# A change to a kernel

A Trainium2 kernel in raw Bass for eight cores. Each change is traced through the code before it is run; then its result is given, and at the end why.

## The reference

~~~python
import math
import jax, jax.numpy as jnp
from jax import lax
import numpy as np
D_MODEL = 2048
BATCH = 4
SEQ = 2048
DEPTH = 1
DA_HEADS = 8
DA_HEAD_DIM = 64
D_ATTN = DA_HEADS * 2 * DA_HEAD_DIM
ROPE_THETA = 500000.0
ROT_DIM = DA_HEAD_DIM // 4
Q_BLOCK = 128
D_CONV = 1024
CONV_WIDTH = 31
NORM_EPS = 1e-6
SUBLN_EPS = 1e-5
LN_EPS = 1e-5
SPLITS = (D_ATTN, D_ATTN, D_ATTN, D_ATTN, 2 * D_CONV, D_CONV, D_MODEL, D_MODEL)
D_IN = D_ATTN * 4 + 2 * D_CONV + D_CONV + 2 * D_MODEL
kernel_name = 'hybrid_diffattn_conformer_gated_merge'
def lambda_init_fn(layer):
    return 0.8 - 0.6 * math.exp(-0.3 * layer)
def rms_norm(x, w, eps):
    xf = x.astype(jnp.float32)
    y = xf * lax.rsqrt(jnp.mean(xf * xf, axis=-1, keepdims=True) + eps)
    return (y * w.astype(jnp.float32)).astype(x.dtype)
def layer_norm(x, g, b, eps):
    xf = x.astype(jnp.float32)
    mu = jnp.mean(xf, axis=-1, keepdims=True)
    xc = xf - mu
    var = jnp.mean(xc * xc, axis=-1, keepdims=True)
    y = xc * lax.rsqrt(var + eps) * g.astype(jnp.float32) + b.astype(jnp.float32)
    return y.astype(x.dtype)
def partial_rotary(x, positions):
    half = ROT_DIM // 2
    inv_freq = ROPE_THETA ** (-jnp.arange(0, ROT_DIM, 2, dtype=jnp.float32) / ROT_DIM)
    ang = positions.astype(jnp.float32)[:, None] * inv_freq[None, :]
    cos = jnp.cos(ang)[None, :, None, None, :]
    sin = jnp.sin(ang)[None, :, None, None, :]
    xf = x.astype(jnp.float32)
    x1 = xf[..., :half]
    x2 = xf[..., half:ROT_DIM]
    r1 = (x1 * cos - x2 * sin).astype(x.dtype)
    r2 = (x2 * cos + x1 * sin).astype(x.dtype)
    return jnp.concatenate([r1, r2, x[..., ROT_DIM:]], axis=-1)
def diff_attention(q, k, v, lam):
    B, S, H, _, d = q.shape
    nb = S // Q_BLOCK
    scale = d ** -0.5
    qb = q.reshape(B, nb, Q_BLOCK, H, 2, d).transpose(1, 0, 2, 3, 4, 5)
    kpos = jnp.arange(S)
    neg = jnp.finfo(jnp.float32).min
    def block(args):
        qblk, i = args
        s = jnp.einsum('bqhcd,bkhcd->bhcqk', qblk, k,
                       preferred_element_type=jnp.float32) * scale
        qpos = i * Q_BLOCK + jnp.arange(Q_BLOCK)
        mask = qpos[:, None] >= kpos[None, :]
        s = jnp.where(mask, s, neg)
        p = jax.nn.softmax(s, axis=-1)
        a = p[:, :, 0] - lam * p[:, :, 1]
        return jnp.einsum('bhqk,bkhe->bqhe', a.astype(v.dtype), v)
    o = lax.map(block, (qb, jnp.arange(nb)))
    return o.transpose(1, 0, 2, 3, 4).reshape(B, S, H, 2 * d)
def causal_depthwise_conv(u, w, b):
    c = u.shape[-1]
    y = lax.conv_general_dilated(
        u, w[:, None, :].astype(u.dtype), window_strides=(1,),
        padding=[(CONV_WIDTH - 1, 0)], dimension_numbers=('NWC', 'WIO', 'NWC'),
        feature_group_count=c)
    return y + b.astype(u.dtype)
def setup_inputs(seed: int = 0) -> dict:
    key = jax.random.key(seed)
    ks = jax.random.split(key, 20)
    f32 = jnp.float32
    L = DEPTH
    def nrm(k, shape, scale):
        return jax.random.normal(k, shape, f32) * scale
    return {
        'x': jax.random.normal(ks[0], (BATCH, SEQ, D_MODEL), f32),
        'norm_pre_w': 1.0 + nrm(ks[1], (L, D_MODEL), 0.01),
        'w_in': nrm(ks[2], (L, D_MODEL, D_IN), D_MODEL ** -0.5),
        'lambda_q1': nrm(ks[3], (L, DA_HEAD_DIM), 0.1),
        'lambda_k1': nrm(ks[4], (L, DA_HEAD_DIM), 0.1),
        'lambda_q2': nrm(ks[5], (L, DA_HEAD_DIM), 0.1),
        'lambda_k2': nrm(ks[6], (L, DA_HEAD_DIM), 0.1),
        'subln_w': 1.0 + nrm(ks[7], (L, 2 * DA_HEAD_DIM), 0.01),
        'w_o_attn': nrm(ks[8], (L, D_ATTN, D_MODEL), D_ATTN ** -0.5),
        'b_glu': nrm(ks[9], (L, 2 * D_CONV), 0.01),
        'w_dw': nrm(ks[10], (L, CONV_WIDTH, D_CONV), CONV_WIDTH ** -0.5),
        'b_dw': nrm(ks[11], (L, D_CONV), 0.01),
        'ln_g': 1.0 + nrm(ks[12], (L, D_CONV), 0.01),
        'ln_b': nrm(ks[13], (L, D_CONV), 0.01),
        'w_pw2': nrm(ks[14], (L, D_CONV, D_MODEL), D_CONV ** -0.5),
        'b_pw2': nrm(ks[15], (L, D_MODEL), 0.01),
        'w_out': nrm(ks[16], (L, D_MODEL, D_MODEL), D_MODEL ** -0.5),
        'norm_post_w': 1.0 + nrm(ks[17], (L, D_MODEL), 0.01),
    }
def reference(x, norm_pre_w, w_in, lambda_q1, lambda_k1, lambda_q2, lambda_k2, subln_w,
              w_o_attn, b_glu, w_dw, b_dw, ln_g, ln_b, w_pw2, b_pw2, w_out, norm_post_w):
    B, S, _ = x.shape
    positions = jnp.arange(S)
    split_points = [int(p) for p in np.cumsum(SPLITS)[:-1]]
    for l in range(DEPTH):
        h = rms_norm(x, norm_pre_w[l], NORM_EPS)
        proj = h @ w_in[l]
        q, k, v, z_a, u_glu, z_c, ga, gc = jnp.split(proj, split_points, axis=-1)
        q = partial_rotary(q.reshape(B, S, DA_HEADS, 2, DA_HEAD_DIM), positions)
        k = partial_rotary(k.reshape(B, S, DA_HEADS, 2, DA_HEAD_DIM), positions)
        v = v.reshape(B, S, DA_HEADS, 2 * DA_HEAD_DIM)
        lam_init = lambda_init_fn(l)
        lam = (jnp.exp(jnp.sum(lambda_q1[l].astype(jnp.float32) * lambda_k1[l].astype(jnp.float32)))
               - jnp.exp(jnp.sum(lambda_q2[l].astype(jnp.float32) * lambda_k2[l].astype(jnp.float32)))
               + lam_init)
        o = diff_attention(q, k, v, lam)
        o = rms_norm(o, subln_w[l], SUBLN_EPS) * (1.0 - lam_init)
        o = o.reshape(B, S, D_ATTN) * jax.nn.silu(z_a)
        y_attn = o @ w_o_attn[l]
        u = u_glu + b_glu[l]
        u = u[..., :D_CONV] * jax.nn.sigmoid(u[..., D_CONV:])
        u = causal_depthwise_conv(u, w_dw[l], b_dw[l])
        u = layer_norm(u, ln_g[l], ln_b[l], LN_EPS)
        u = jax.nn.silu(u) * jax.nn.silu(z_c)
        y_conv = u @ w_pw2[l] + b_pw2[l]
        m = jax.nn.sigmoid(ga) * y_attn + jax.nn.sigmoid(gc) * y_conv
        out = m @ w_out[l]
        x = x + rms_norm(out, norm_post_w[l], NORM_EPS)
    return x
~~~

## The kernel

This version passes the check below. Parts that the changes do not touch are left out, as marked.

~~~python
import math
from contextlib import ExitStack
import numpy as np
import ml_dtypes
import concourse.bass as bass
import concourse.mybir as mybir
from concourse.bass_utils import run_bass_kernel_spmd
F32 = mybir.dt.float32
BF16 = mybir.dt.bfloat16
I32 = mybir.dt.int32
AF = mybir.ActivationFunctionType
ALU = mybir.AluOpType
AX = mybir.AxisListType
D = 2048
S = 2048
# ... lines 16 to 23 left out
class Trk:
    ENG = ('pe', 'act', 'dve', 'pool', 'sp')
# ... lines 26 to 37 left out
    def _wait(self, e, key, val):
        if self.seen[e].get(key, 0) >= val:
            return
        if key == e and val > self.cnt[e]:
            return
        self.seen[e][key] = val
        self.prog[e].append(('wait', key, val))
# ... lines 45 to 58 left out
    def _record(self, tok, reads, writes):
        for r in reads:
            lst = self.readers.setdefault(r, [])
            for i, (k, v) in enumerate(lst):
                if k == tok[0]:
                    lst[i] = (k, max(v, tok[1]))
                    break
            else:
                lst.append(tok)
        for w in writes:
            self.lastw[w] = tok
            self.readers[w] = []
    def op(self, e, fn, reads=(), writes=(), sig=True):
        self._deps(e, reads, writes)
        if sig:
            self.cnt[e] += 1
            tok = (e, self.cnt[e])
            if e == 'pe':
                self.pe_dirty = False
        else:
            tok = (e, self.cnt[e] + 1)
            if e == 'pe':
                self.pe_dirty = True
        self.prog[e].append(('op', fn, sig))
        self._record(tok, reads, writes)
        return tok
    def dma(self, e, out, in_, reads=(), writes=(), key=None):
        assert key is not None
        if key not in self.dsem:
            self.dsem[key] = self.es.enter_context(self.nc.semaphore("d%d" % len(self.dsem)))
        self._deps(e, reads, writes)
        self.dcnt[key] = self.dcnt.get(key, 0) + 16
        self.prog[e].append(('dma', (out, in_), key))
        tok = (key, self.dcnt[key])
        self._record(tok, reads, writes)
        return tok
    def handover(self, olds, news):
        best = {}
        for o in olds:
            tk = self.lastw.get(o)
            toks = list(self.readers.get(o, ()))
            if tk is not None:
                toks.append(tk)
# ... lines 102 to 147 left out
def emit(nc, half_d, progs):
# ... lines 149 to 156 left out
    with nc.Block() as block:
# ... lines 158 to 170 left out
        def _(eng):
            run('sp', eng)
# ... lines 173 to 184 left out
P_GLU, P_ZA, P_Q0, P_Q, P_K0, P_K, P_F = 0, 8, 12, 13, 16, 17, 28
# ... lines 186 to 189 left out
class Half:
    def __init__(self, half):
        self.half = half
        if half == 0:
# ... lines 194 to 198 left out
            self.fill = ((('v', 1), ('z', 0, 1)), (('v', 2), ('z', 2)), (('z', 3), ('v', 3), ('z', 4)), (('z', 5, 6, 7),))
        else:
# ... lines 201 to 205 left out
            self.fill = ((('v', 1), ('z', 0)), (('z', 1), ('v', 2)), (('z', 2, 3), ('v', 3)), (('z', 4, 5, 6, 7),))
# ... lines 207 to 213 left out
    def steps(self):
        out = []
        for si, (q0, nq) in enumerate(self.slots):
            t0 = self.first // 128 + q0
            lst = []
            if nq == 2:
                lst.append([(t0, 0, 256, 0, True), (t0 + 1, 128, 128, 256, True)])
                lst += [[(k, 0, 256, 0, False), (k + 1, 0, 256, 256, False)] for k in range(0, t0, 2)]
            else:
                r = t0 % 4
                ent = [(t0 - r + i, 0, 128, 128 * i, False) for i in range(r)] + [(t0, 0, 128, 128 * r, True)]
                lst.append(ent)
                lst += [[(k + i, 0, 128, 128 * i, False) for i in range(4)] for k in range(0, t0 - r, 4)]
            for n, ent in enumerate(lst):
                out.append((si, q0, nq, ent, n == 0, n == len(lst) - 1))
        return out
def build():
# ... lines 231 to 234 left out
    io = {"xf": dram("xf", [S * D], F32),
          "xr": dram("xr", [1152, D], F32),
          "wp": dram("wp", [44, 128, 4096], F32),
          "wop": dram("wop", [8, 128, 4096], F32),
# ... lines 239 to 245 left out
          "usc": dram("usc", [8, 128, 1184], BF16, kind="Internal"),
# ... lines 247 to 249 left out
    with es:
        ps = es.enter_context(nc.psum_tensor("ps", [128, 4096], F32))[:, :]
# ... lines 252 to 254 left out
        for half in range(2):
            with ExitStack() as mem:
                t = Trk(nc, es, sem, dsem)
                program(nc, t, Half(half), io, ps, mem)
                progs.append(t)
# ... lines 260 to 262 left out
    def __init__(self, base, at=0):
        self.base, self.at = base, at
# ... lines 265 to 275 left out
def program(nc, t, H, io, ps, mem):
    NO, NH, NU, NX, HALO, NT, NK = H.no, H.nh, H.nu, H.nx, H.halo, H.nt, H.nk
    XM, FM = max(n for _, n in H.xg), max(n for _, n in H.fg)
    NG = len(H.fg)
# ... lines 280 to 282 left out
    def sb(name, cols, dt):
        return mem.enter_context(nc.sbuf_tensor("%s%d" % (name, half), [128, cols], dt))[:, :]
    hTo_a = sb("hTo", 16 * NH, BF16)
    hTx_a = sb("hTx", 16 * NX, BF16) if NX else None
    wring = sb("wring", 16384, BF16)
    zoz_a = sb("zoz", NT * 1024, BF16)
    uT_a = sb("uT", 8 * NU, BF16)
# ... lines 290 to 295 left out
    hTo = hTo_a.rearrange("p (a n) -> p a n", a=16)
    hTx = hTx_a.rearrange("p (a n) -> p a n", a=16) if NX else None
# ... lines 298 to 326 left out
    def bank(b, n=512, off=0):
        return ps[:, 512 * b + off:512 * b + off + n]
# ... lines 329 to 332 left out
    Sx = m.f32(NX) if NX else None
    So_end = m.at
    u4 = m.bf(4 * NU).rearrange("p (j n) -> p j n", j=4)
# ... lines 336 to 338 left out
    dgx = [md.f32(128) for k in range(9)] if NX else []
    mq = Bump(r1, So_end)
    xsq = [mq.f32(4 * XM) for k in range(2)]
    m.at = max(m.at, mq.at)
# ... lines 343 to 350 left out
    xso = [m.f32(4 * 160).rearrange("p (a n) -> p a n", a=4) for k in range(4)] if NX else []
    Rx = Bump(r1, rx_at).f32(NX) if NX else None
# ... lines 353 to 378 left out
    if not NX:
# ... lines 380 to 385 left out
    if NX:
        m2 = Bump(hTx_a)
        ozT = m2.bf(8 * NO).rearrange("p (h n) -> p h n", h=8)
        wopb = [m2.bf(4096).rearrange("p (w a n) -> p w a n", w=2, a=8) for k in range(2)]
    else:
        ozT = m.bf(8 * NO).rearrange("p (h n) -> p h n", h=8)
        wopb = [b.bf(4096).rearrange("p (w a n) -> p w a n", w=2, a=8) for b in (m, mo)]
    mi = Bump(zoz_a)
    xs.append(mi.f32(4 * XM))
# ... lines 395 to 402 left out
    def load_panel(k, slot):
        dst = wring[:, 4096 * slot:4096 * (slot + 1)]
        for c in range(4):
            t.dma('pool', dst[:, 1024 * c:1024 * (c + 1)], io["wp"][k, :, 1024 * c:1024 * (c + 1)],
                  writes=[('W', slot, c)], key=('Wk', slot, c))
    loaded = set()
    def load_upto(k):
        for n in range(k + 1):
            if n < P_F and n not in loaded:
                loaded.add(n)
                load_panel(n, n % 4)
# ... lines 414 to 418 left out
    t.dma('act', cfs[:, 0:CF_N], io["cf"], writes=['cf'], key='cf')
    t.dma('act', cbs, io["cb"], writes=['cb'], key='cb')
# ... lines 421 to 452 left out
    def piece(base, c, n, q, k):
        at = (base + c) * D + 512 * n * q
        return io["xf"][at:at + 512 * n].rearrange("(p a n) -> p a n", p=128, a=4)
    def x_load(idx):
        g, q = divmod(idx, 4)
        c, n = H.xg[g]
        t.dma('sp', xs[idx % 8][:, :, 0:n], piece(0, c, n, q, idx), writes=[('xs', idx % 8)], key=('xs', idx % 8))
    def xt_load(idx):
        g, q = divmod(idx, 4)
        c, n = H.xtg[g]
        t.dma('sp', xso[idx % 4], piece(NH, c, n, q, idx), writes=[('xso', idx % 4)], key=('xso', idx % 4))
# ... lines 464 to 478 left out
    def own_half(idx):
        g, q = divmod(idx, 4)
        c, n = H.xg[g]
        x_half(xs[idx % 8][:, :, 0:n], ('xs', idx % 8), q, n, hTo[:, 4 * q:4 * q + 4, c:c + n], ('hTo', g, q))
# ... lines 483 to 500 left out
    def halo_copy():
        t.op('dve', lambda e: e.tensor_copy(out=hTx[:, :, NX - 32:NX], in_=hTo[:, :, 0:32]), reads=[('hTo', 0, q) for q in range(4)],
             writes=[('hTx', 7, q) for q in range(4)])
        t.op('dve', lambda e: e.tensor_copy(out=Sx[:, NX - 32:NX], in_=So[:, 0:32]), reads=[('So', 0)], writes=[('Sx', 7)])
    own_res = [('hTo', g, q) for g in range(3) for q in range(4)]
    oth_res = [('hTx', k, q) for k in range(8) for q in range(4)] if NX else []
    own_r = [('R1', g) for g in range(3)]
    def sum_cols(srcs, rd):
        for i, sv in enumerate(srcs):
            t.op('pe', lambda e, i=i, sv=sv: e.matmul(bank(6, 1, i), lhsT=sv, rhs=onesf[:, 0:1], start=True, stop=True),
                 reads=['onesf'] + rd, writes=[('ps', 6)], sig=(i == len(srcs) - 1))
# ... lines 512 to 514 left out
    def own_sums(g):
        sum_cols([So[:, c:c + 128] for c in tiles_of(g)], [('So', g)])
    def own_roots(g):
        rsqrt(rgrp[:, g, :], bank(6, 3), 3, 1024.0 / D, 1e-6, [('ps', 6)], [('rgrp', g)])
# ... lines 519 to 521 left out
    def own_factors(g):
        c0, n = H.xg[g]
        for i, c in enumerate(tiles_of(g)):
            t.op('pe', lambda e, i=i, c=c: e.matmul(bank(7, 128, c - c0), lhsT=onesf, rhs=dg[i], start=True, stop=True),
                 reads=['onesf', ('dg', i)], writes=[('ps', 7)])
        t.op('act', lambda e: e.activation(out=R1[:, c0:c0 + n], in_=bank(7, n), func=AF.Copy), reads=[('ps', 7)], writes=[('R1', g)])
    def own_cols():
        sum_cols([So[:, HALO + 128 * i:HALO + 128 * i + 128] for i in range(NT)], [('So', g) for g in range(3)])
        rsqrt(rcol[:, NX // 128:NK], bank(6, NT), NT, 1024.0 / D, 1e-6, [('ps', 6)], ['rcolo'])
    def oth_sums():
        sum_cols([Sx[:, 128 * i:128 * i + 128] for i in range(9)], [('Sx', k) for k in range(8)])
        rsqrt(rcol[:, 0:9], bank(6, 9), 9, 1024.0 / D, 1e-6, [('ps', 6)], ['rcolx'])
    def oth_factors():
        for i in range(9):
            t.op('dve', lambda e, i=i: e.tensor_scalar(out=dgx[i], in0=ident, scalar1=rcol[:, i:i + 1], scalar2=1024.0, op0=ALU.mult, op1=ALU.mult),
                 reads=['cb', 'rcolx'], writes=[('dgx', i)])
    def oth_spread():
        for g in range(3):
            b = 7 - g
            for i in range(3):
                t.op('pe', lambda e, i=i, g=g, b=b: e.matmul(bank(b, 128, 128 * i), lhsT=onesf, rhs=dgx[3 * g + i], start=True, stop=True),
                     reads=['onesf', ('dgx', 3 * g + i)], writes=[('ps', b)], sig=(i == 2))
            t.op('act', lambda e, g=g, b=b: e.activation(out=Rx[:, 384 * g:384 * g + 384], in_=bank(b, 384), func=AF.Copy),
                 reads=[('ps', b)], writes=[('Rx', g)])
    gbase = {}
    gcnt = [0, 0]
    def glu_mm(cc, g, base=None, quart=False, mid=None, spare=None):
        w, rw = panel(P_GLU + cc)
        c, n = H.xg[g]
        if base is None:
            base = 2 * (gcnt[0] % 2)
            gcnt[0] += 1
        gbase[cc, g] = base
        step = 4 if quart else 16
        for k, (d0, x) in enumerate((d0, x) for d0 in range(0, 16, step) for x in (1, 0)):
            for dc in range(d0, d0 + step):
                t.op('pe', lambda e, dc=dc, x=x: e.matmul(
                    bank(base + x, n), lhsT=w[:, dc, 128 * x:128 * x + 128], rhs=hTo[:, dc, c:c + n],
                    start=(dc == 0), stop=(dc == 15)), reads=[rw[dc // 4], ('hTo', g, dc // 4)], writes=[('ps', base + x)], sig=(dc == 15))
            if mid and k == (3 if quart else 0):
                mid()
            if spare and k in (1, 3, 5):
                spare()
    def glu_ev(cc, g):
        par = gcnt[1] % 2
        gcnt[1] += 1
        base = gbase[cc, g]
        c, n = H.xg[g]
        Rg = R1[:, c:c + n]
        tgv, tav = tg_b[par][:, 0:n], ta[par][:, 0:n]
        u0 = c + 32 - HALO
        t.op('dve', lambda e: e.tensor_tensor(out=tgv, in0=bank(base + 1, n), in1=Rg, op=ALU.mult),
             reads=[('ps', base + 1), ('R1', g)], writes=[('tg', par)])
        t.op('act', lambda e: e.activation(out=tgv, in_=tgv, func=AF.Sigmoid, bias=bglu[:, 8 + cc:9 + cc]),
             reads=[('tg', par), 'cf'], writes=[('tg', par)])
        t.op('dve', lambda e: e.tensor_tensor(out=tav, in0=bank(base, n), in1=Rg, op=ALU.mult),
             reads=[('ps', base), ('R1', g)], writes=[('ta', par)])
        t.op('dve', lambda e: e.scalar_tensor_tensor(out=uT[:, cc, u0:u0 + n], in0=tav, scalar=bglu[:, cc:cc + 1],
                                                     in1=tgv, op0=ALU.add, op1=ALU.mult),
             reads=[('ta', par), ('tg', par), 'cf'], writes=[('uT', cc, g)])
        if g == 2:
            t.dma('sp', io["usc"][cc, :, 0:NU], uT[:, cc, :], reads=[('uT', cc, k) for k in range(3)] + ['uT0'], writes=[('usc', cc)], key=('usc', cc))
# ... lines 584 to 590 stand in the diff
        t.op('dve', lambda e: e.tensor_tensor(
            out=wdg[cc % 2], in0=p32.unsqueeze(1).to_broadcast([128, 32, 32]),
            in1=w4v[:, cc, :].unsqueeze(2).to_broadcast([128, 32, 32]), op=ALU.mult),
            reads=['cb', 'cw'], writes=[('wdg', cc % 2)])
    ccnt = [0]
    def conv(cc):
        rd = [('wdg', cc % 2)] + [('u4', i) for i in range(4)]
        for th, (c, n) in enumerate(H.fg):
            b = 4 + ccnt[0] % 2
            ccnt[0] += 1
            for q in range(8):
                for j in range(4):
                    t.op('pe', lambda e, q=q, j=j, c=c, n=n, b=b: e.matmul(
                        ps[32 * j:32 * j + 32, 512 * b:512 * b + n], lhsT=wdg[cc % 2][:, j * 8 + q, :],
                        rhs=u4[:, j, c + 1 + 4 * q:c + 1 + 4 * q + n], start=(q == 0), stop=(q == 7)),
                        reads=rd, writes=[('ps', b)], sig=(q == 7 and j == 3))
            hc = slice(c, c + n)
            yv = ysq[:, 0:n]
            t.op('act', lambda e, b=b, hc=hc, n=n: e.activation(out=yT[:, cc, hc], in_=bank(b, n), func=AF.Identity, bias=bdw[:, cc:cc + 1]),
                 reads=[('ps', b), 'cf'], writes=[('yT', cc, th)])
            if cc == 0:
                t.op('act', lambda e, hc=hc: e.activation(out=s2[:, hc], in_=yT[:, cc, hc], func=AF.Square),
                     reads=[('yT', cc, th)], writes=[('s2', th)])
            else:
                t.op('act', lambda e, hc=hc, yv=yv: e.activation(out=yv, in_=yT[:, cc, hc], func=AF.Square),
                     reads=[('yT', cc, th)], writes=['ysq'])
                a0, an = (yT[:, 0, hc], ('yT', 0, th)) if cc == 1 else (s1[:, hc], ('s1', th))
                t.op('dve', lambda e, hc=hc, a0=a0: e.tensor_tensor(out=s1[:, hc], in0=a0, in1=yT[:, cc, hc], op=ALU.add),
                     reads=[an, ('yT', cc, th)], writes=[('s1', th)])
                t.op('dve', lambda e, hc=hc, yv=yv: e.tensor_tensor(out=s2[:, hc], in0=s2[:, hc], in1=yv, op=ALU.add),
                     reads=[('s2', th), 'ysq'], writes=[('s2', th)])
    all_s1 = [('s1', g) for g in range(NG)]
    all_s2 = [('s2', g) for g in range(NG)]
    def stats():
        for k, sv, nm in ((0, s1, 's1'), (1, s2, 's2')):
            for th, (c, n) in enumerate(H.fg):
                b = 2 + NG * k + th
                t.op('pe', lambda e, b=b, sv=sv, c=c, n=n: e.matmul(bank(b, n), lhsT=onesf, rhs=sv[:, c:c + n], start=True, stop=True),
                     reads=['onesf', (nm, th)], writes=[('ps', b)])
        def banks(b):
            return ps[:, 512 * b:512 * (b + NG)].rearrange("p (g n) -> p g n", g=NG)[:, :, 0:FM]
        def grp(v):
            return v.rearrange("p (g n) -> p g n", g=NG)
        t.op('act', lambda e: e.activation(out=grp(s1), in_=banks(2), func=AF.Copy), reads=[('ps', 2 + k) for k in range(NG)], writes=all_s1)
        t.op('dve', lambda e: e.tensor_tensor(out=s2, in0=s1, in1=s1, op=ALU.mult), reads=all_s1, writes=all_s2)
        t.op('dve', lambda e: e.tensor_tensor(out=grp(s2), in0=banks(2 + NG), in1=grp(s2), op=ALU.subtract),
             reads=[('ps', 2 + NG + k) for k in range(NG)] + all_s2, writes=all_s2)
        t.op('act', lambda e: e.activation(out=s2, in_=s2, func=AF.Sqrt, bias=eps5), reads=all_s2 + ['eps5'], writes=all_s2)
    def stats_end():
        t.op('dve', lambda e: e.reciprocal(out=s2, in_=s2), reads=all_s2, writes=all_s2)
    def ln_epi(cc):
        yn = [('yT', cc, g) for g in range(NG)]
        t.op('dve', lambda e: e.tensor_tensor(out=yT[:, cc, :], in0=yT[:, cc, :], in1=s1, op=ALU.subtract), reads=yn + all_s1, writes=yn)
        t.op('dve', lambda e: e.tensor_tensor(out=yT[:, cc, :], in0=yT[:, cc, :], in1=s2, op=ALU.mult), reads=yn + all_s2, writes=yn)
        t.op('act', lambda e: e.activation(out=uT[:, cc, 32:NU], in_=yT[:, cc, :], func=AF.Silu, scale=lng[:, cc:cc + 1], bias=lnb[:, cc:cc + 1]),
             reads=yn + ['cf'], writes=[('uT', cc, g) for g in range(3)] + [('u2T', cc, g) for g in range(NG)])
    class Banks:
        def __init__(self, ids):
            self.ids, self.n = ids, 0
        def take(self):
            self.n += 1
            return self.ids[(self.n - 1) % len(self.ids)]
    def tok_tile(kt):
        if kt < NX // 128:
            return (lambda dc: hTx[:, dc, 128 * kt:128 * kt + 128]), oth_res
        c = HALO + 128 * kt - NX
        return (lambda dc: hTo[:, dc, c:c + 128]), own_res
    def proj_chunks(pk, tiles, box, banks, evac):
        def pc(c):
# ... lines 660 to 665 left out
            for dc in range(8 * (c % 2), 8 * (c % 2) + 8):
                t.op('pe', lambda e, dc=dc: e.matmul(bank(b, 256, 256 * x), lhsT=get(dc), rhs=w[:, dc, :], start=(dc == 0), stop=(dc == 15)),
                     reads=[box['rw'][dc // 4]] + rd, writes=[('ps', b)], sig=(dc == 15 and x == len(tiles) - 1))
# ... lines 669 to 674 left out
    def za_unit(g, tiles, banks):
        def evac(b):
# ... lines 677 to 679 left out
            i0 = tiles[0] - NX // 128
            for x in range(k):
                t.op('act', lambda e, x=x: e.activation(out=zat[p][:, 256 * x:256 * x + 256], in_=bank(b, 256, 256 * x), func=AF.Silu,
# ... lines 683 to 691 left out
    ksw = io["ks"].rearrange("h (c j d) n -> j (h c) d n", c=2, j=8, d=8)
    qsw = io["qs"].rearrange("h (c j d) n -> j (h c) d n", c=2, j=8, d=8)
    kcnt = [0]
    def moving(g):
        c, n, t0, own = KG[g]
        if own:
            return (lambda dc: hTo[:, dc, c:c + n]), own_res, R1[:, c:c + n], own_r
        return (lambda dc: hTx[:, dc, c:c + n]), oth_res, Rx[:, c:c + n], [('Rx', c // 384)]
    def chunk_mm(pk, ci, g, b):
# ... lines 701 to 703 left out
        for dc in range(16):
            t.op('pe', lambda e, dc=dc: e.matmul(bank(b, n), lhsT=w[:, dc, 128 * ci:128 * ci + 128], rhs=get(dc), start=(dc == 0), stop=(dc == 15)),
                 reads=[rw[dc // 4]] + rd, writes=[('ps', b)], sig=(dc == 15))
    def chunk_out(isq, j, g, fill):
# ... lines 708 to 710 left out
        at = t0 - H.first if isq else t0
        fill(kst[k][:, 0:n], ('kst', k))
        t.dma('sp', (qsw if isq else ksw)[j][:, :, at:at + n], kst[k][:, 0:n], reads=[('kst', k)],
              writes=[('qs' if isq else 'ks', j, g)], key=('kst', k))
    def kq_plain(pk, isq, jp, ci, g, banks):
# ... lines 716 to 719 left out
        chunk_out(isq, 2 * jp + ci, g, lambda o, nm: t.op(
            'dve', lambda e: e.tensor_tensor(out=o, in0=bank(b, n), in1=rv, op=ALU.mult), reads=[('ps', b)] + rn, writes=[nm]))
    def pair2(v, n):
        return v[:, 0:2 * n].rearrange("p (a n) -> p a n", a=2)
    def cs_load(g):
        n = KG[g][1]
        t.dma('sp', csb[:, 0:2 * n], io["cst"][g, :, 0:2 * n], writes=['csb'], key='csb')
# ... lines 727 to 731 left out
    def kq_rope(pk, isq, g, banks):
# ... lines 733 to 737 left out
        for ci in range(2):
            t.op('dve', lambda e, ci=ci: e.tensor_tensor(out=r[ci], in0=bank(bs[ci], n).unsqueeze(1).to_broadcast([128, 2, n]), in1=pair2(crs, n), op=ALU.mult),
# ... lines 740 to 745 left out
    def load_head(h):
        t.dma('sp', KT[h % 2], io["ks"][h, :, 0:128 * NK], reads=[('ks', j, g) for j in range(8) for g in range(len(KG))], writes=[('KT', h % 2)], key=('KT', h % 2))
        t.dma('sp', QT[h % 2], io["qs"][h, :, 0:NO], reads=[('qs', j, g) for j in range(8) for g in range(NG)], writes=[('QT', h % 2)], key=('QT', h % 2))
    vcnt = [0]
    def v_unit(g, tiles, banks):
        slot = g % 2
        def evac(b):
            vcnt[0] += 1
            for x, kt in enumerate(tiles):
                sv = bank(b, 256, 256 * x).rearrange("p (h e) -> p h e", h=2)
# ... lines 756 to 769 left out
    def emit_qk(n):
# ... lines 771 to 775 left out
        for k, (kt, qo, qn, o, masked) in enumerate(ent):
            for c in range(2):
                t.op('pe', lambda e, kt=kt, qo=qo, qn=qn, o=o, c=c: e.matmul(
                    bank(pb + c, qn, o), lhsT=KT[hp][64 * c:64 * c + 64, 128 * kt:128 * kt + 128],
                    rhs=QT[hp][64 * c:64 * c + 64, 128 * q0 + qo:128 * q0 + qo + qn], start=True, stop=True),
                    reads=rd, writes=[('ps', pb + c)], sig=(k == len(ent) - 1 and c == 1))
# ... lines 782 to 786 left out
        for kt, qo, qn, o, masked in ent:
            if masked:
                masks.append((et[:, :, o:o + 128], ('ET', n % 3)))
# ... lines 790 to 796 left out
    def emit_pv(n):
# ... lines 798 to 801 left out
        for i, (kt, sub, o) in enumerate(todo):
            begin = first and sub not in [y[1] for y in todo[:i]]
            final = last and sub not in [y[1] for y in todo[i + 1:]]
            for c in range(2):
                t.op('pe', lambda e, kt=kt, sub=sub, o=o, c=c, begin=begin, final=final: e.matmul(
                    bank(4 + sub, 129, 256 * c), lhsT=et[:, c, o:o + 128], rhs=VA[slot][:, kt, hl, 0:129],
                    start=(begin and c == 0), stop=(final and c == 1)),
                    reads=[('ET', n % 3), ('VA', slot, kt), ('Vone', slot)], writes=[('ps', 4 + sub)],
                    sig=c == 1 and (i == len(todo) - 1 or final))
# ... lines 811 to 834 left out
    def finalize(h, si, q0, nq):
# ... lines 836 to 850 left out
        def late(q, key, cost, e):
            q.append((key, ready, cost, e))
# ... lines 853 to 899 left out
    def oz_turns(h, banks):
        def turn(i0, i1):
# ... lines 902 to 904 left out
            for i in range(i0, i1):
                t.op('pe', lambda e, i=i: e.transpose(out=bank_bf(b)[:, 128 * (i - i0):128 * (i - i0) + 128], in_=zoz[:, i, 128 * h:128 * h + 128],
                                                      identity=ident),
                     reads=[('oz', i, h), 'cb'], writes=[('ps', b)], sig=(i == i1 - 1))
# ... lines 909 to 915 left out
    def zc_pieces(cc, g, banks):
        box = {}
        c0, n = H.fg[g]
        def pc(c):
# ... lines 920 to 922 left out
            b, w = box['b'], box['w']
            get, rd, rv, rn = moving(g)
            for dc in range(4 * c, 4 * c + 4):
                t.op('pe', lambda e, dc=dc: e.matmul(bank(b, n), lhsT=w[:, dc, 128 * (cc % 2):128 * (cc % 2) + 128], rhs=get(dc),
                                                     start=(dc == 0), stop=(dc == 15)),
                     reads=[box['rw'][dc // 4]] + rd, writes=[('ps', b)], sig=(dc == 15))
            if c == 3:
                p = g % 2
                uv = uT[:, cc, 32 + c0:32 + c0 + n]
                zv, sv = zt[p][:, 0:n], zs[:, 0:n]
                run_zlate(True)
                t.op('dve', lambda e: e.tensor_tensor(out=zv, in0=bank(b, n), in1=rv, op=ALU.mult), reads=[('ps', b)] + rn, writes=[('zt', p)])
                spent('dve', 0.6)
                t.op('pool', lambda e: e.tensor_tensor(out=zw[p][:, 0:n], in0=uv, in1=zv, op=ALU.mult),
                     reads=[('zt', p), ('u2T', cc, g)], writes=[('zw', p)])
                def tanh():
                    t.op('act', lambda e: e.activation(out=sv, in_=zv, func=AF.Tanh, scale=0.5), reads=[('zt', p)], writes=['zs'])
                def prods():
                    t.op('dve', lambda e: e.scalar_tensor_tensor(out=uv, in0=sv, scalar=1.0, in1=zw[p][:, 0:n], op0=ALU.add, op1=ALU.mult),
                         reads=[('zw', p), 'zs'], writes=[('u2T', cc, g)])
                    spent('dve', 0.6)
                zlate.extend((tanh, prods))
        return [lambda c=c: pc(c) for c in range(4)]
    def wait_for(e, names):
        t._deps(e, names, [])
    def own_run(i):
        own_half(i)
        own_sq(i)
        if i % 4:
            own_sum(i - 1)
        if i % 4 == 3:
            own_sum(i)
    for i in range(4):
        x_load(i)
    wait_for('pool', [('xs', 1)])
    load_upto(0)
    wait_for('sp', [('W', 0, 1)])
    for i in range(4, 8):
        x_load(i)
    wait_for('pool', [('xs', 5)])
    load_upto(1)
    for i in range(4):
        own_run(i)
    wait_for('sp', [('W', 1, 1)])
    for i in range(4):
        x_load(8 + i)
    wait_for('pool', [('xs', 1)])
    load_upto(2)
    t.dma('sp', cw, io["cw"], writes=['cw'], key='cw')
    if HALO == 0:
        t.op('dve', lambda e: e.memset(uT[:, :, 0:32], 0.0), writes=['uT0'])
    def spare(k, q):
        for x in range(k):
            t.op('pe', lambda e: e.matmul(bank(5, 256), lhsT=hTo[:, 4 * q, 0:128], rhs=hTo[:, 4 * q, 0:256], start=True, stop=True),
                 reads=[('hTo', 0, q)], writes=[('ps', 5)], sig=(x == k - 1))
    spare(14, 1)
    glu_mm(0, 0, 0, quart=True)
    own_sums(0)
    spare(6, 3)
    own_half(4)
    own_half(5)
    own_roots(0)
    own_half(6)
    own_half(7)
    own_sq(4)
    own_sq(5)
    if NX:
        wait_for('sp', [('xs', 2)])
        for i in range(4):
            xt_load(i)
    glu_mm(0, 1, 2, quart=True, spare=lambda: spare(3, 3))
    own_factors(0)
    glu_ev(0, 0)
    own_sum(4)
    own_sq(6)
    own_sum(5)
    own_sq(7)
# ... lines 1000 to 1006 stand in the diff
    own_roots(1)
    own_half(10)
    own_half(11)
    glu_mm(0, 2, 0, quart=True, mid=lambda: own_factors(1))
    glu_ev(0, 1)
    glu_mm(2, 0, 2)
    own_sq(8)
    own_sq(9)
    glu_ev(1, 1)
    own_sum(8)
    own_sq(10)
    own_sum(9)
    own_sq(11)
    glu_mm(2, 1, 4)
    glu_ev(2, 0)
    own_sum(10)
    own_sum(11)
    t.handover([('xs', k) for k in range(7)], all_s1 + all_s2 + [('yT', cc, g) for cc in range(8) for g in range(NG)])
    t.handover([('xsq', k) for k in range(2)], [('wdg', 0), ('wdg', 1), 'ysq'] + [('u4', i) for i in range(4)])
    glu_mm(1, 2, 2, mid=lambda: own_sums(2))
    glu_ev(2, 1)
    own_roots(2)
    glu_mm(2, 2, 4, mid=lambda: own_factors(2))
    glu_ev(0, 2)
    shift_load(0)
    wd_build(0)
    glu_ev(1, 2)
    own_cols()
    if NX:
        halo_copy()
    nx = [0]
    NP = 4 * len(H.xtg)
    def oth_run():
        if nx[0] > 0:
            oth_sum(nx[0] - 1)
            if nx[0] + 3 < NP:
                xt_load(nx[0] + 3)
        if nx[0] < NP:
            oth_half(nx[0])
        nx[0] += 1
    glu_ev(2, 2)
    nc_ = [0]
    def next_conv():
        c = nc_[0]
        nc_[0] += 1
        conv(c)
        if c + 1 < 8:
            shift_load(c + 1)
            wd_build(c + 1)
    for n, (cc, g) in enumerate((cc, g) for cc in range(3, 8) for g in range(3)):
        glu_mm(cc, g)
        if n % 3 == 2:
            next_conv()
        glu_ev(cc, g)
        if NX and n % 3 < 2:
            oth_run()
    t.op('dve', lambda e: e.tensor_scalar(out=sublnw, in0=sublnw, scalar1=1.0 - LAM_INIT, scalar2=None, op0=ALU.mult),
         reads=['cf'], writes=['sublnw'])
    t.op('dve', lambda e: e.tensor_scalar(out=bpw2x, in0=bpw2, scalar1=2.0, scalar2=None, op0=ALU.mult),
# ... lines 1066 to 1072 stand in the diff
        if n in (3, 8, 13):
            next_conv()
        za_unit(g, u, zb)
        if NX and n % 4 < 3:
            oth_run()
    phase0 = [('So', k) for k in range(3)] + [('Sx', k) for k in range(8)] + [('xso', k) for k in range(4)] + [('dgx', k) for k in range(9)]
    phase1 = [('u4', i) for i in range(4)] + [('wdg', 0), ('wdg', 1)] \
        + ['ysq', ('ta', 0), ('ta', 1), ('tg', 0), ('tg', 1), ('zat', 0), ('zat', 1), ('dg', 0), ('dg', 1), ('dg', 2)]
    lnbuf = all_s1 + all_s2 + [('yT', cc, g) for cc in range(8) for g in range(NG)]
    kqbuf = ['csb', 'crs', ('rp', 0), ('rp', 1)] + [('kst', k) for k in range(4)]
    t.handover(phase1, kqbuf)
    cs_load(0)
    stats()
    kb = Banks(list(range(8)))
    epi = [0]
    def next_epi():
        if epi[0] < 8:
            ln_epi(epi[0])
            epi[0] += 1
    for g in range(NG):
        cs_scale(g)
        cs_load(g + 1 if g + 1 < NG else 0)
        kq_rope(P_Q0, True, g, kb)
        if g == 0:
            stats_end()
    qp = [(jp, ci, g) for jp in range(1, 4) for ci in range(2) for g in range(NG)]
    for n, (jp, ci, g) in enumerate(qp):
        kq_plain(P_Q + jp - 1, True, jp, ci, g, kb)
        if NX and nx[0] <= NP:
            oth_run()
        elif n % 4 == 3:
            next_epi()
    if NX:
        assert nx[0] == NP + 1
        oth_sums()
        t.handover([('So', k) for k in range(3)] + [('Sx', k) for k in range(8)], [('dgx', k) for k in range(9)])
        t.handover([('xso', k) for k in range(4)], [('Rx', k) for k in range(3)])
        oth_factors()
    for g in range(len(KG)):
        cs_scale(g)
        if g + 1 < len(KG):
            cs_load(g + 1)
        kq_rope(P_K0, False, g, kb)
        if NX and g == 0:
            oth_spread()
    kp = [(jp, ci, g) for jp in range(1, 4) for ci in range(2) for g in range(len(KG))]
    for n, (jp, ci, g) in enumerate(kp):
        kq_plain(P_K + jp - 1, False, jp, ci, g, kb)
        if n % 2 == 1:
            next_epi()
    assert epi[0] == 8
    attbuf = [('KT', 0), ('KT', 1), ('QT', 0), ('QT', 1), ('Vone', 0), ('Vone', 1)] + [('VA', k, u) for k in range(2) for u in range(NK)] \
        + [('ET', k) for k in range(3)] + [('osb', p, i) for p in range(4) for i in range(NT)] + [('accs', k) for k in range(NA)] + [('zw', 0), ('zw', 1)] \
        + ['t0s', ('zt', 0), ('zt', 1), 'zs']
    t.handover(phase0 + phase1 + lnbuf + kqbuf + [('Rx', k) for k in range(3)], attbuf)
    load_head(0)
    load_head(1)
    lam_setup()
    for k in range(2):
        t.op('dve', lambda e, k=k: e.memset(VA[k][:, :, :, 128:130], 1.0), writes=[('Vone', k)])
# ... lines 1133 to 1138 stand in the diff
    for g in range(4):
# ... lines 1140 to 1145 stand in the diff
                for u in units(0, NK):
                    fill += v_unit(what[1], u, fb)
            else:
# ... lines 1149 to 1158 stand in the diff
        for w in weights:
            assert next(att) == w
            got += w
            upto = min(len(fill), int(round(len(fill) * got / total)))
            while done < upto:
                fill[done]()
                spent('pe', 0.8)
                pump()
                done += 1
        assert done == len(fill)
    for _ in att:
        raise AssertionError
    run_zlate(True)
    while urgent:
# ... lines 1173 to 1192 stand in the diff
        for h in (6, 7):
# ... lines 1194 to 1200 stand in the diff
        wgc = wring[:, 4096 * sc:4096 * (sc + 1)].rearrange("p (a n) -> p a n", a=16)
        cs = slice(128 * ci, 128 * ci + 128)
        c0, n = H.fg[tg]
        b0 = 4 * (it % 2)
        for k, w, slot in ((0, wga, sa), (1, wgc, sc)):
            for dc in range(16):
                t.op('pe', lambda e, dc=dc, k=k, w=w: e.matmul(
                    bank(b0 + k, n), lhsT=w[:, dc, cs], rhs=hTo[:, dc, HALO + c0:HALO + c0 + n], start=(dc == 0), stop=(dc == 15)),
                    reads=[('W', slot, dc // 4)] + own_res, writes=[('ps', b0 + k)], sig=(dc == 15))
        for fc in range(8):
            t.op('pe', lambda e, fc=fc: e.matmul(
                bank(b0 + 3, n), lhsT=wopb[pi % 2][:, 1, fc, cs], rhs=uT[:, fc, 32 + c0:32 + c0 + n], start=(fc == 0), stop=(fc == 7)),
                reads=[('wop', pi % 2)] + [('u2T', c, tg) for c in range(8)], writes=[('ps', b0 + 3)], sig=(fc == 7))
    def merge_tail(it, pi, ci, tg):
        nch = pi * 2 + ci
        cs = slice(128 * ci, 128 * ci + 128)
        c0, n = H.fg[tg]
        b0 = 4 * (it % 2)
        for fc in range(8):
            t.op('pe', lambda e, fc=fc: e.matmul(
                bank(b0 + 2, n), lhsT=wopb[pi % 2][:, 0, fc, cs], rhs=ozT[:, fc, c0:c0 + n], start=(fc == 0), stop=(fc == 7)),
                reads=[('wop', pi % 2)] + ozT_all, writes=[('ps', b0 + 2)], sig=(fc == 7))
        Rg = R1[:, HALO + c0:HALO + c0 + n]
        f1v, f2v, sgav, sgcv = (v[:, 0:n] for v in (f1, f2, sga, sgc))
        for k, sg, nm in ((0, sgav, 'sga'), (1, sgcv, 'sgc')):
            t.op('dve', lambda e, k=k, sg=sg: e.tensor_tensor(out=sg, in0=bank(b0 + k, n), in1=Rg, op=ALU.mult), reads=[('ps', b0 + k)] + own_r, writes=[nm])
            t.op('act', lambda e, sg=sg: e.activation(out=sg, in_=sg, func=AF.Sigmoid), reads=[nm], writes=[nm])
        t.op('dve', lambda e: e.tensor_tensor(out=f1v, in0=bank(b0 + 2, n), in1=sgav, op=ALU.mult), reads=[('ps', b0 + 2), 'sga'], writes=['f1'])
        t.op('dve', lambda e: e.scalar_tensor_tensor(out=f2v, in0=bank(b0 + 3, n), scalar=bpw2x[:, nch:nch + 1], in1=sgcv, op0=ALU.add, op1=ALU.mult),
             reads=[('ps', b0 + 3), 'sgc', 'bpw2x'], writes=['f2'])
        t.op('dve', lambda e: e.scalar_tensor_tensor(out=mT[:, nch, c0:c0 + n], in0=f2v, scalar=0.5, in1=f1v, op0=ALU.mult, op1=ALU.add),
             reads=['f1', 'f2'], writes=[('mT', nch, tg)])
    it = 0
    for pi in range(8):
        for ci in range(2):
            for tg in range(NG):
                if it == 0:
                    merge_head(0, 0, 0, 0)
                    merge_head(1, 0, 0, 1)
                    f_begin()
                elif it > 1:
                    merge_head(it, pi, ci, tg)
                merge_tail(it, pi, ci, tg)
                it += 1
        for n in (2 * pi + 4, 2 * pi + 5):
            if n < 16:
                f_load(n)
        if pi + 2 < 8:
            wop_load(pi + 2)
        if 2 <= pi < 6:
            woutA_load(pi - 2)
        if pi == 6:
# ... lines 1253 to 1258 left out
    t.handover([('u2T', c, g) for c in range(8) for g in range(NG)] + [('uT', c, g) for c in range(8) for g in range(3)], ['junkG', 'wvs'])
    def g_mm(i, npn):
# ... lines 1261 to 1263 left out
        for dc in range(16):
            wsrc = woutA if npn < 2 else woutB
            wres = [('woutA', dc // 4)] if npn < 2 else [('W', dc // 4, c) for c in range(4)]
            t.op('pe', lambda e, dc=dc, wsrc=wsrc: e.matmul(
                bank(b), lhsT=mT[:, dc, i * 128:(i + 1) * 128], rhs=wsrc[:, dc, c0:c0 + 512], start=(dc == 0), stop=(dc == 15)),
                reads=wres + [('mT', dc, tg) for _, tg in mres], writes=[('ps', b)], sig=(dc == 15))
    def g_load(i):
        t.dma('sp', xr[i % 2], io["xr"][128 * i:128 * i + 128, :], writes=[('xr', i % 2)], key=('xr', i % 2))
# ... lines 1272 to 1279 left out
    def g_out(i):
# ... lines 1281 to 1287 left out
        for hh in range(2):
# ... lines 1289 to 1296 left out
            t.dma('sp', io["out"][i * 128:(i + 1) * 128, c0:c0 + 1024], ov, reads=[('ost', par, hh)], key=('out', par, hh))
    def g_last(i):
# ... lines 1299 to 1303 left out
        for k in range(4):
# ... lines 1305 to 1309 left out
            t.op('dve', lambda e, k=k: e.tensor_tensor(out=ov(k), in0=bank(b0 + k), in1=wvs[:, 512 * k:512 * k + 512], op=ALU.mult),
                 reads=[('ps', b0 + k), 'wvs', ('ssq4', k)], writes=[('ol', k)])
        g_root(i, [])
        for k in range(4):
# ... lines 1314 to 1316 left out
            t.dma(('sp', 'act')[k % 2], io["out"][i * 128:(i + 1) * 128, 512 * k:512 * k + 512], ov(k), reads=[('ol', k)], key=('outl', k))
    t.dma('sp', wvs, io["wvec"], writes=['wvs'], key='wvs')
# ... lines 1319 to 1333 left out
    t.wait_all_dma('sp', [('out', p, hh) for p in range(2) for hh in range(2)] + [('outl', k) for k in range(4)])
# ... lines 1335 to 1361 left out
def feature_major(x, groups):
    out = []
    for c, n in groups:
        v = x[c:c + n].reshape(n, 4, 4, 128).transpose(1, 3, 2, 0)
        out.append(np.ascontiguousarray(v).reshape(-1))
    return np.concatenate(out)
def make_in_maps(inputs):
# ... lines 1369 to 1375 left out
    wop = np.ascontiguousarray(np.stack([w_o, w_p]).transpose(3, 2, 0, 1, 4)).reshape(8, 128, 4096)
# ... lines 1377 to 1382 left out
    for core in range(8):
        b = core // 2
        H = Half(core % 2)
# ... lines 1386 to 1395 left out
        maps.append({"half": np.full((1, 1), H.half, np.int32), "xf": xf, "xr": xr, "wp": wp, "wop": wop, "wout": wout,
                     "cf": cf, "cw": cw, "cb": cb, "cst": cst, "wvec": wvec})
    return maps
def kernel(**inputs):
# ... lines 1400 to 1403 left out
    for core in range(8):
        H = Half(core % 2)
        out[core // 2, H.first:H.first + H.no] = np.asarray(res.results[core]["out"], np.float32)[0:H.no]
    return out
~~~

## The check

Each version is built for the chip and then run in the instruction-level simulator with its race detector on. The run must end, and the outputs must be finite and agree with the reference within bounds. A version can fail by a data race, a semaphore race, a deadlock, NaN or inf, wrong values, a read of memory that it has not written, or a refusal by the build. The simulator fills memory that was never written with NaN and refuses most reads of bytes that still belong to an earlier tile. The race detector takes semaphore waits and drains, with what follows from them, as order. Queue order serves between TensorE's matmuls and transposes, except in the row-tile case below; on another engine it does not order a compute instruction's write after an earlier compute instruction's read, whatever the distance. It also counts as data races, when nothing orders them, two engines on one PSUM bank and 32-partition quadrant, reads included; two matmuls from different row tiles of one tiling mode into one bank and quadrant; and two Pool instructions in which different Q7 cores both read or both write the same 16 partitions, the cores being counted from each operand's start partition. A wait on an engine's compute instruction covers its earlier compute instructions. Most reads of SBUF or PSUM bytes last written under another tensor's name are refused, padding included.

## Change 1, to the kernel above

~~~diff
--- before.py
+++ after.py
@@ -584,7 +584,7 @@
     def shift_load(cc):
         v = io["usc"][cc].rearrange("(j c) n -> c j n", j=4)
         for i in range(4):
-            tok = t.dma('sp', u4[32 * i:32 * i + 32, :, 0:NU - 3], v[:, :, i:i + NU - 3], reads=[('usc', cc)], writes=[('u4', i)], key='u4')
+            tok = t.dma('act' if NX and cc else 'sp', u4[32 * i:32 * i + 32, :, 0:NU - 3], v[:, :, i:i + NU - 3], reads=[('usc', cc)], writes=[('u4', i)], key='u4')
         for i in range(4):
             t.lastw[('u4', i)] = tok
     def wd_build(cc):
@@ -1000,7 +1000,10 @@
     glu_mm(1, 0, 0)
     own_sum(6)
     own_sum(7)
-    glu_mm(1, 1, 4, mid=lambda: own_sums(1))
+    def sums1():
+        spare(10, 3)
+        own_sums(1)
+    glu_mm(1, 1, 4, mid=sums1)
     glu_ev(1, 0)
     own_half(8)
     own_half(9)
@@ -1066,7 +1069,7 @@
          reads=['cf'], writes=['bpw2x'])
     t.handover([('xs', 7)], [('oz', i, h) for i in range(NT) for h in range(8)])
     t.handover([('ta', 0), ('ta', 1), ('tg', 0), ('tg', 1)], [('zat', 0), ('zat', 1)])
-    zb = Banks([0, 1, 2, 3])
+    zb = Banks([2, 3, 0, 1])
     own_units = units(NX // 128, NK)
     zu = [(g, u) for g in range(4) for u in own_units]
     for n, (g, u) in enumerate(zu):
@@ -1133,6 +1136,10 @@
     for u in units(0, NK):
         for f in v_unit(0, u, kb):
             f()
+    def f_load(n):
+        load_panel(P_F + n, n % 4)
+    def wop_load(pi):
+        t.dma('pool', wopb[pi % 2].rearrange("p w a n -> p (w a n)"), io["wop"][pi], writes=[('wop', pi % 2)], key=('wop', pi % 2))
     att = att_stream()
     fb = Banks([6, 7])
     per = len(pairs) // 4
@@ -1140,6 +1147,10 @@
         fill = []
         if g == 3:
             t.handover(oth_res + lnbuf + ['cw', ('lj', 0), ('lj', 1)], ozT_all + [('wop', 0)] + ([('wop', 1)] if NX else []))
+            f_load(0)
+            f_load(1)
+            for k in range(2 if NX else 1):
+                wop_load(k)
         turns = [f for h in range(6) for f in oz_turns(h, fb)]
         for what in H.fill[g]:
             if what[0] == 'v':
@@ -1149,10 +1160,14 @@
                 zcu = [(cc, k) for cc in what[1:] for k in range(NG)]
                 for n, (cc, k) in enumerate(zcu):
                     fill += zc_pieces(cc, k, fb)
+                    if (cc, k) == (5, NG - 1):
+                        fill.append(lambda: f_load(2))
                     if g == 3 and n >= 2:
                         for _ in range(-(-len(turns) // (len(zcu) - n))):
                             fill.append(turns.pop(0))
         assert g < 3 or not turns
+        if g == 3:
+            fill.append(lambda: f_load(3))
         weights = [1.0 for pr in pairs[per * g:per * g + per] for y in range(2 if pr[6] else 1)]
         total = sum(weights[:-3])
         done, got = 0, 0.0
@@ -1173,20 +1188,11 @@
         run_first(urgent)
     while lazy:
         run_first(lazy)
-    def f_load(n):
-        load_panel(P_F + n, n % 4)
-    def wop_load(pi):
-        t.dma('pool', wopb[pi % 2].rearrange("p w a n -> p (w a n)"), io["wop"][pi], writes=[('wop', pi % 2)], key=('wop', pi % 2))
     def woutA_load(q4):
         t.dma('pool', woutA[:, 4 * q4:4 * q4 + 4, :].rearrange("p a n -> p (a n)"), io["wout"][q4], writes=[('woutA', q4)], key=('woutA', q4))
     def woutB_load(q4):
         t.dma('pool', wring[:, 4096 * q4:4096 * (q4 + 1)], io["wout"][4 + q4],
               writes=[('W', q4, c) for c in range(4)], key=('woutB', q4))
-    f_load(0)
-    f_load(1)
-    wop_load(0)
-    f_load(2)
-    f_load(3)
     t.handover(attbuf, [('mT', n, g) for n in range(16) for g in range(NG)] + [('woutA', q) for q in range(4)] + [('ost', 1, 0), ('ost', 1, 1)])
     def f_begin():
         tb = Banks([2, 6])
@@ -1194,7 +1200,8 @@
             for f in oz_turns(h, tb):
                 f()
         t.handover([('oz', i, h) for i in range(NT) for h in range(8)], ['sga', 'sgc', 'f1', 'f2'] + ([] if NX else [('wop', 1)]))
-        wop_load(1)
+        if not NX:
+            wop_load(1)
     def merge_head(it, pi, ci, tg):
         sa, sc = (2 * pi) % 4, (2 * pi + 1) % 4
         wga = wring[:, 4096 * sa:4096 * (sa + 1)].rearrange("p (a n) -> p a n", a=16)
~~~

### Trace

1. Hunks in order.
 - `shift_load`: the four `u4` DMAs go to the `act` queue when `NX and cc`; buffer `u4`, DRAM `usc`, semaphore key `'u4'`.
 - `sums1`: ten `spare` matmuls join `own_sums(1)` as the `mid` of `glu_mm(1, 1, 4, ...)`; PSUM banks 4, 5, 6, tile `hTo`.
 - `zb`: bank order becomes 2, 3, 0, 1 for `za_unit`.
 - `f_load` and `wop_load` are defined earlier, before `att_stream()`.
 - At `g == 3`: `f_load(0)`, `f_load(1)` and `wop_load(k)` for two or one slots; `wring` slots 0 and 1, `wopb`.
 - Fill list: `f_load(2)` after the pieces of `(5, NG - 1)`, and `f_load(3)` at the end of group 3.
 - The old definitions and the five load calls after the attention are removed.
 - `f_begin`: `wop_load(1)` only when `not NX`.

2. `shift_load`. Each `cc` issues four DMAs, each adding 16 to `'u4'`, so `cc = 0` ends at 64, `cc = 1` at 128, `cc = 7` at 512. `t.lastw[('u4', i)] = tok` makes every reader wait for the last value. Can a wait for 128 be met by increments of another round? Round 1 writes `('u4', i)`, and its recorded readers are the matmuls of `conv(0)`, whose own wait was for 64. `conv(c)` precedes `shift_load(c + 1)` in `next_conv`. So the round on `act` starts only after the `sp` round has fully landed, and the full total means all four landed. This agrees with the DMA page of the Trainium skill, which says only the full increment proves landing. The read of `usc[cc]` carries `reads=[('usc', cc)]`, a different key, so `act` gets a wait.

3. Can `act` block for ever there? `conv(0)` runs at `cc = 3`, when `glu_ev(1, 2)` has already been emitted and has issued the `usc[1]` store. At `cc = 7`, `conv(4)` is followed by `shift_load(5)`, and `glu_ev(5, 2)` was emitted at the end of trip `cc = 5`. In the `zu` loop `conv(5)` to `conv(7)` follow the same order. Every awaited token comes earlier in emission, so no cycle arises. The operands are unchanged: 32 partitions of `u4` each time.

4. `sums1`. The call is `glu_mm(1, 1, 4, mid=sums1)` with `quart=False`. So `base = 4` and `step = 16`, and the generator yields `(0, 1)` then `(0, 0)`. Trip `k = 0` has `x = 1`: sixteen matmuls into `bank(base + x, n)`, which is bank 5, `start` at `dc = 0`, `stop` at `dc = 15`, `writes=[('ps', 5)]`. That is the complete gate projection for channel group 1 and token group 1. Then `if mid and k == (3 if quart else 0)` is true and `mid()` runs. Trip `k = 1` with `x = 0` afterwards fills bank 4.

5. What does `mid()` touch? `spare(10, 3)` issues ten times `e.matmul(bank(5, 256), lhsT=hTo[:, 4 * q, 0:128], rhs=hTo[:, 4 * q, 0:256], start=True, stop=True)`. The bank is the literal 5. Has anything evacuated the gate from bank 5 by then? The reader is `glu_ev(1, 1)`, with `in0=bank(base + 1, n)` and `gbase[1, 1] = 4`. It is emitted after the `own_roots(1)` block and `glu_mm(2, 0, 2)`, much later. So the result is still in bank 5 when the spares write it.

6. Does a spare overwrite or add? `start=True` clears the written-bits of the bank and overwrites the columns it names; the PSUM page of the Trainium skill says such a matmul overwrites its outputs and leaves unnamed bytes as they were. Columns 0 to 255 of bank 5 then hold a product of `hTo` with itself, and columns 256 to n - 1 keep the true gate. Nothing rewrites them: the next users before `glu_ev(1, 1)` are `glu_mm(0, 2, 0)` in banks 0 and 1, `own_factors(1)` in bank 7, and `glu_mm(2, 0, 2)` in banks 2 and 3. `glu_mm(2, 1, 4)` reuses bank 5 only after that reader.

7. Would this appear as a race instead? The overwriting write and the earlier write are both TensorE, where queue order serves, with all 128 contraction rows and no differing row tiles. `glu_ev(1, 1)` depends on the last writer of `('ps', 5)`, which is now the spare's token, and waits for it. The tracker sees an ordinary write after write and does not object. The `dc = 15` matmul is signalled, so the PE state at `mid()` is the same as for the `own_sums(1)` already called there. No race and no refusal follows from this place.

8. Were earlier spares harmless? `spare(14, 1)` and `spare(6, 3)` surround `glu_mm(0, 0, 0)` in banks 0 and 1, and the `spare` hook of `glu_mm(0, 1, 2)` runs beside banks 2 and 3. Bank 5 held nothing live. Only the new call meets a live bank 5.

9. Size of the error. `glu_ev(1, 1)` multiplies bank 5 by `R1`, applies a sigmoid and uses that as the gate of `uT[:, 1, ...]`. The spare gives sums over 128 features of products of two tokens' entries, with a large diagonal for equal tokens, in place of a projection of about unit size. If `hTo` carries unit-scale `x`, off-diagonal values are near 11 and the sigmoid saturates. At any smaller scale the gate is still unrelated to the right one. 128 of 1024 channels are wrong for up to 256 tokens, and the causal convolution, the layer norm, `w_pw2` and `w_out` carry that to every feature of those rows. All values stay finite.

10. `zb`. Each `za_unit` bank carries its resource through `('ps', b)`. A changed rotation changes waits only; no fixed bank is assumed by the printed caller. Closed.

11. `f_load` early. Panels 20 to 27 hold four V and four z panels. Counting by the fill order, z4 and z5 fall on panel 26 (slot 2) and z6 and z7 on panel 27 (slot 3). Slots 0 and 1 then hold 24 and 25, finished before group 3. `f_load(2)` follows the last piece of `cc = 5`, and `f_load(3)` follows every z piece. The writes name `('W', slot, c)`, so readers already emitted are waited for. The body of `panel` is left out; the printed lines show no conflict.

12. `wop_load` at `g == 3`. With `NX`, `wopb` lies on `hTx_a`; `('v', 3)` is in fill group 2, so its `hTx` reads are emitted before the handover of `oth_res` to `('wop', 0)` and `('wop', 1)`. Without `NX` slot 0 is handed over from `lnbuf` and slot 1 stays in `f_begin`, after the `oz` handover. `wop_load(0)` and `wop_load(1)` are each called once per half. Closed on the printed lines.

13. Weighing. The moved loads and the `act` queue hold as far as the printed lines go. The certain fault, on every schedule and in both halves, is the spare matmuls writing bank 5 between the gate accumulation and its evacuation. It is ordered and finite, and no build rule is met, so the forecast is outputs that differ from the reference.

Verdict before the run: it gives wrong values (chance of passing: 4 in 100).

### Result

The version gave wrong values.

~~~text
output 0 (4, 2048, 2048): relative error 7.060e-02 (under 2e-2 is asked for); farthest at (1, 1522, 1668): 2.23466157913208 for 0.49212920665740967
~~~

## Trying a fix

Steps 5 and 6 found this fault: the spares overwrite the finished gate in bank 5. Relative error 7.060e-02 against 2e-2 is the finite damage step 9 follows; (1, 1522, 1668), 2.23466157913208 against 0.49212920665740967, is its farthest output. Bank 4 is still unstarted at that `mid`.

~~~diff
--- before.py
+++ after.py
@@ -974,6 +974,6 @@
     def spare(k, q):
         for x in range(k):
-            t.op('pe', lambda e: e.matmul(bank(5, 256), lhsT=hTo[:, 4 * q, 0:128], rhs=hTo[:, 4 * q, 0:256], start=True, stop=True),
-                 reads=[('hTo', 0, q)], writes=[('ps', 5)], sig=(x == k - 1))
+            t.op('pe', lambda e: e.matmul(bank(4, 256), lhsT=hTo[:, 4 * q, 0:128], rhs=hTo[:, 4 * q, 0:256], start=True, stop=True),
+                 reads=[('hTo', 0, q)], writes=[('ps', 4)], sig=(x == k - 1))
     spare(14, 1)
     glu_mm(0, 0, 0, quart=True)
~~~

The gate stays in bank 5 until `glu_ev(1, 1)`. Bank 4 receives spares only before the `x = 0` matmuls of `glu_mm(1, 1, 4)`, whose `start=True` replaces them, in TensorE queue order. The earlier spares find bank 4 unused too. The number of matmuls and signals is unchanged. What remains is a second fault hidden by the first, in the moved loads or in the left-out lines, which the printed code makes unlikely. Chance of passing: 93 in 100.

The patched version passed the check.

The pass confirms that bank 4 is a safe target for the spares at the printed calls; the patched version was not run on a chip. The patch cures the fault: the gate keeps bank 5 until its reader, and no part of the change is given up. The bank is still a literal, so a further call while bank 4 holds unread results would repeat the slip. No run tested the moved loads alone, so they are not proven singly.

## Why change 1 failed

By the Trainium skill's PSUM page a matmul with `start=True` overwrites the outputs it names, so a finished result must be read before such a matmul names its columns of the bank. Before the change the same `mid` ran only `own_sums(1)`, in bank 6, which left the gate alone.

A chip would compute the same wrong gate: the code and the PSUM page settle it (not run).

The trace in hindsight. Steps 4 to 6 decided it, and step 7 rightly explained why the tracker stays silent. The counts hold when recounted: 4 × 16 = 64 per `u4` round and 512 after eight; panel 26 in slot 2 and panel 27 in slot 3; `conv(4)` at `cc = 7`.

Step 9's figure near 11 is conditional on the scale of `hTo`, which is left out. Step 11 rested on the unprinted body of `panel`. The trace named no second fault. The patched version keeps the `act` queue, the bank order of `zb` and the early loads, so the doubts of steps 2, 3, 10, 11 and 12 are settled for the simulator only, and only together.

To carry over. When filler matmuls with a hard-coded PSUM bank are added at a new call point, list which banks hold finished but unread results or partly accumulated sums there, counting the half already accumulated by the enclosing matmul group. A dependency tracker that takes the filler as the bank's newest write will order the overwrite rather than report it.
